# A change to a kernel

A Trainium2 kernel in raw Bass. Each change is traced through the code before it is run; then its result is given, and at the end why.

## The inputs

From the reference program:

~~~python
D_MODEL = 1024
BATCH = 1
SEQ = 1024
DEPTH = 1
DEC_BATCH = 8
DEC_SEQ = 4
PAST_LEN = 2048
PAGE_SIZE = 128
DH = 64
NSA_H = 8
NSA_KVH = 2
NSA_R = NSA_H // NSA_KVH
CMP_L = 32
CMP_S = 16
CMP_HID = 128
SEL_L = 64
SEL_N = 16
WIN = 512
SSD_H = 8
SSD_P = 64
SSD_INNER = SSD_H * SSD_P
SSD_G = 2
SSD_N = 64
SSD_CONV = 4
SSD_CONV_DIM = SSD_INNER + 2 * SSD_G * SSD_N
SSD_CHUNK = 128
DIL_PAIRS = ((128, 1), (512, 4), (2048, 16))
DIL_HG = 4
DIL_H = DIL_HG * len(DIL_PAIRS)
MEM_LEN = 256
MEM_H = 4
MEM_DH = 64
D_FF = 2816
FFN_CONV = 3
Q_BLOCK = 128
EPS = 1e-6
NEG = -1.0e30
FORCE_BONUS = 1.0e4
IN_SIZES = (NSA_H * DH, 6 * NSA_KVH * DH, 3 * NSA_H, SSD_INNER, SSD_CONV_DIM, SSD_H, 3 * DIL_H * DH, 3 * D_MODEL)
IN_COLS = sum(IN_SIZES)
kernel_name = 'hybrid_nsa_ssd_dilated_decoder_step'
~~~

The reference program's inputs, by name, type and shape:

~~~text
x_prompt: float32 [1, 1024, 1024]
x_sample: float32 [8, 4, 1024]
cache_nsa_kv: float32 [1, 160, 128, 4, 2, 64]
cache_nsa_win: float32 [1, 8, 512, 2, 2, 64]
state_ssm: float32 [1, 8, 8, 64, 64]
state_ssd_conv: float32 [1, 8, 3, 768]
cache_dil_w128: float32 [1, 8, 128, 2, 4, 64]
cache_dil_w512: float32 [1, 8, 512, 2, 4, 64]
cache_dil_w2048: float32 [1, 8, 2048, 2, 4, 64]
cache_mem_kv: float32 [1, 8, 256, 2, 4, 64]
state_ffn_conv: float32 [1, 8, 2, 5632]
page_table: int32 [8, 16]
mem_prompt: float32 [1, 256, 1024]
norm_g: float32 [1, 6, 1024]
w_in: float32 [1, 1024, 7968]
nsa_pe: float32 [1, 2, 32, 64]
nsa_cmp_w1: float32 [1, 2, 2048, 128]
nsa_cmp_w2: float32 [1, 2, 128, 64]
ssd_conv_w: float32 [1, 4, 768]
ssd_conv_b: float32 [1, 768]
ssd_dt_bias: float32 [1, 8]
ssd_a_log: float32 [1, 8]
ssd_d: float32 [1, 8]
ssd_norm_g: float32 [1, 512]
w_br_a: float32 [1, 512, 1024]
w_br_b: float32 [1, 512, 1024]
w_br_c: float32 [1, 256, 1024]
w_out: float32 [1, 1024, 1024]
mem_norm_g: float32 [1, 1024]
w_mq: float32 [1, 1024, 256]
w_mkv: float32 [1, 1024, 512]
w_mo: float32 [1, 256, 1024]
ffn_w_up: float32 [1, 1024, 5632]
ffn_conv_w: float32 [1, 3, 5632]
ffn_conv_b: float32 [1, 5632]
ffn_w_down: float32 [1, 2816, 1024]
~~~

## The kernel

This version passes the check below. Parts that the changes do not touch are left out, as marked.

~~~python
from contextlib import ExitStack
import numpy as np
import concourse.bass as bass
from concourse import mybir
F32 = mybir.dt.float32
I32 = mybir.dt.int32
ALU = mybir.AluOpType
ACT = mybir.ActivationFunctionType
AX = mybir.AxisListType
P = 128
D = 1024
DK = D // P
# ... lines 13 to 25 left out
WIN = 512
# ... lines 27 to 33 left out
MEM = 256
# ... lines 35 to 39 left out
NCMP = (PAST + DT - CMP_L) // CMP_S + 1
NCMP_P = (SEQ - CMP_L) // CMP_S + 1
NSEL = -(-(PAST + DT) // SEL_L)
C_Q = 0
C_KV = C_Q + NSA_H * DH
C_GATE = C_KV + 6 * KVH * DH
C_Z = C_GATE + 3 * NSA_H
# ... lines 47 to 71 left out
        return self.sems[-1]
def clear(nc, pool):
    for sem in Stage.used:
        pool.sem_clear(sem)
        nc.release_semaphore(sem)
    Stage.used = []
def stand(eng, aside):
    eng.sem_inc(aside, 1)
def wide(ap, n):
    return ap.unsqueeze(2).broadcast_to([ap.shape[0], ap.shape[1], n])
class Lane:
    def __init__(self, steps, pe=None, act=None, dve=None, pool=None, sp=None):
        self.steps = steps
        self.pe, self.act, self.dve, self.pool, self.sp = pe, act, dve, pool, sp
def together(nc, *plan):
    order = sorted((start + (k + 0.5) * length / lane.steps, i)
                   for i, (lane, start, length) in enumerate(plan) for k in range(lane.steps))
    def turns(eng, programs, early=False):
        own = [program(eng) if program else iter(()) for program in programs]
        if early:
            for program in own:
                next(program, None)
        for _, i in order:
            next(own[i], None)
        done = object()
        while own:
            own = [program for program in own if next(program, done) is not done]
    with nc.Block() as block:
        @block.tensor
        def _(pe):
            turns(pe, [lane.pe for lane, _, _ in plan])
        @block.scalar
        def _(act):
            turns(act, [lane.act for lane, _, _ in plan])
        @block.vector
        def _(dve):
            turns(dve, [lane.dve for lane, _, _ in plan])
        @block.gpsimd
        def _(pool):
            clear(nc, pool)
            turns(pool, [lane.pool for lane, _, _ in plan], True)
        @block.sync
        def _(sp):
            turns(sp, [lane.sp for lane, _, _ in plan], True)
class Dense:
    RING = 4
    def __init__(self, nc, st, u_T, ins, proj, graw, parts):
        self.u_T, self.proj, self.graw, self.parts = u_T, proj, graw, parts
        self.third = TOK // 3
        self.w = st.sb("w", [P, 2, max(DK * (n if kind == "proj" else 2 * P) for kind, _, n in parts)])
        self.ob = st.sb("ob", [P, self.RING, max(n if kind == "proj" else self.third for kind, _, n in parts)])
        self.ps = [st.ps(f"ps{i}", [P, 512]) for i in range(2)]
        self.w_in = [st.sem("w0_in"), st.sem("w1_in")]
        self.product = st.sem("product")
        self.copied = [st.sem("copied_even"), st.sem("copied_odd")]
# ... lines 127 to 134 stand in the diff
            self.landed.append(landed[i % 2])
        self.taken = 0
    def view(self, i):
        kind, _, n = self.parts[i]
        if kind == "proj":
            return self.w[:, i % 2, 0:DK * n].rearrange("p (k n) -> p k n", n=n)
        return self.w[:, i % 2, 0:DK * 2 * P].rearrange("p (k b n) -> p k b n", b=2, n=P)
    def chunk(self, u):
        i, j = self.units[u]
        kind, _, n = self.parts[i]
        return -(-n // 4) if kind == "proj" and TILES[j][1] == NS else None
    def shape(self, u):
        i, j = self.units[u]
        kind, _, n = self.parts[i]
        if self.chunk(u):
            return P, self.chunk(u)
        return (TILES[j][1], n) if kind == "proj" else (P, self.third)
    def stores(self, u):
        return 2 if self.chunk(u) and self.parts[self.units[u][0]][2] % 4 else 1
    def stored_by(self, s, n_units):
        return 16 * sum(self.stores(u) for u in range(s, n_units, self.RING))
    def load(self, sp, i):
        kind, a, n = self.parts[i]
        if kind == "proj":
            sp.dma_start(self.view(i), self.w_k[:, :, a:a + n]).then_inc(self.w_in[i % 2], 16)
        else:
            for x in range(2):
                m, b = divmod(a + x, 3)
                sp.dma_start(self.view(i)[:, :, x, :], self.w_gate[:, :, b, m * P:(m + 1) * P]).then_inc(self.w_in[i % 2], 16)
    def store(self, sp, u):
        i, j = self.units[u]
        kind, a, n = self.parts[i]
        rows, cols = self.shape(u)
        sp.wait_ge(self.copied[u % 2], u // 2 + 1)
        if self.chunk(u):
            wide_ones = 4 if n % 4 == 0 else 3
            out = self.proj[SEQ:TOK, a:a + wide_ones * cols].rearrange("t (c j) -> c t j", j=cols)
            sp.dma_start(out, self.ob[0:wide_ones * NS, u % self.RING, 0:cols]).then_inc(self.stored[u % self.RING], 16)
            if n % 4:
                sp.dma_start(self.proj[SEQ:TOK, a + 3 * cols:a + n],
                             self.ob[3 * NS:P, u % self.RING, 0:n - 3 * cols]).then_inc(self.stored[u % self.RING], 16)
        elif kind == "proj":
            r0 = TILES[j][0]
            sp.dma_start(self.proj[r0:r0 + rows, a:a + n], self.ob[0:rows, u % self.RING, 0:n]).then_inc(self.stored[u % self.RING], 16)
        else:
            x, c = divmod(j, 3)
            m, b = divmod(a + x, 3)
            sp.dma_start(self.graw[b, m * P:(m + 1) * P, c * self.third:(c + 1) * self.third],
                         self.ob[:, u % self.RING, 0:self.third]).then_inc(self.stored[u % self.RING], 16)
# ... lines 184 to 190 stand in the diff
        def pe_program(pe):
            for u in range(lo, hi):
                i, j = self.units[u]
                kind, a, n = parts[i]
# ... lines 195 to 201 stand in the diff
                for k in range(DK):
                    if self.chunk(u):
                        for c in range(4):
                            c0, c1 = c * cols, min((c + 1) * cols, n)
                            mm = pe.matmul(self.ps[u % 2][c * NS:(c + 1) * NS, 0:c1 - c0], self.u_T[:, k, SEQ:TOK],
                                           self.view(i)[:, k, c0:c1], start=(k == 0), stop=(k == DK - 1))
                    elif kind == "proj":
                        r0 = TILES[j][0]
                        mm = pe.matmul(self.ps[u % 2][0:rows, 0:cols], self.u_T[:, k, r0:r0 + rows], self.view(i)[:, k, :],
                                       start=(k == 0), stop=(k == DK - 1))
                    else:
                        x, c = divmod(j, 3)
                        mm = pe.matmul(self.ps[u % 2][:, 0:cols], self.view(i)[:, k, x, :], self.u_T[:, k, c * third:(c + 1) * third],
                                       start=(k == 0), stop=(k == DK - 1))
                    if k < DK - 1:
                        yield
                mm.then_inc(self.product, 1)
                yield
        def copy_out(eng, copy, sides):
            for u in range(lo, hi):
                for _ in range(DK - 1):
                    yield
                if u % 2 in sides:
                    rows, cols = self.shape(u)
                    eng.wait_ge(self.product, u + 1)
                    if u >= ring:
                        eng.wait_ge(self.stored[u % ring], self.stored_by(u % ring, u))
                    narrow = self.chunk(u) and 4 * cols - parts[self.units[u][0]][2]
                    if narrow:
                        copy(self.ob[3 * NS:P, u % ring, 0:cols - narrow], self.ps[u % 2][3 * NS:P, 0:cols - narrow])
                        rows = 3 * NS
                    copy(self.ob[0:rows, u % ring, 0:cols], self.ps[u % 2][0:rows, 0:cols]).then_inc(self.copied[u % 2], 1)
                yield
        def act_program(act):
            return copy_out(act, act.copy, on_act)
        def dve_program(dve):
            return copy_out(dve, dve.tensor_copy, [side for side in range(2) if side not in on_act])
# ... lines 239 to 253 stand in the diff
                    yield
            self.store(sp, hi - 1)
            if settle:
                yield
                self.written(sp, hi)
        return Lane(DK * n_units, pe_program, act_program, dve_program, None, sp_program)
def front_lanes(nc, st, ins, outs, u_T, x_rows, ident, ident_in, copied):
    RING = 4
    cols = 2 * DG * DH
    tiles = [(r0, m, x_rows(t), u_T, 0) for t, (r0, m) in enumerate(TILES)]
    n, own = len(tiles), len(tiles) + MEM // P
    xt = st.sb("x", [P, RING, D])
    junk = st.sb("junk", [P, D])
    ss = st.sb("ss", [P, 4, 2])
    grow = st.sb("grow", [DK, 2, P])
    gcol = st.sb("gcol", [P, 2, DK])
    m_T = st.sb("m_T", [P, DK, MEM])
    w = st.sb("w", [P, DK, cols])
    rows = junk[:, :].rearrange("p (t c) -> p t c", c=cols)
    ps = st.ps("ps", [P, 4, P])
    gain_in, gain_turned, gain_ready = st.sem("gain_in"), st.sem("gain_turned"), st.sem("gain_ready")
    x_in, w_in = [st.sem(f"x_in{i}") for i in range(RING)], st.sem("w_in")
    squared, meaned, rooted, scaled = st.sem("squared"), st.sem("meaned"), st.sem("rooted"), st.sem("scaled")
    turned, product, kv_copied, stored = st.sem("turned"), st.sem("product"), st.sem("kv_copied"), st.sem("stored")
    tiles += [(t * P, P, ins["mem_prompt"][0, t * P:(t + 1) * P, :], m_T, 1) for t in range(MEM // P)]
    first, second = range(n), range(n, own)
    def pe_tiles(pe, ts):
        for t in ts:
            m = tiles[t][1]
            for j in range(2):
                pe.wait_ge(scaled, 2 * t + 2)
                if t or j:
                    pe.wait_ge(copied, 2 * t + j)
                for k in range(4):
                    mm = pe.transpose(ps[:, k, 0:m], xt[0:m, t % RING, (4 * j + k) * P:(4 * j + k + 1) * P], ident[0:m, 0:m])
                mm.then_inc(turned, 1)
                yield
    def pe_norm(pe):
        pe.wait_ge(ident_in, 16)
        pe.wait_ge(gain_in, 32)
        for i in range(2):
            mm = pe.transpose(ps[:, i, 0:DK], grow[:, i, :], ident[0:DK, 0:DK])
        mm.then_inc(gain_turned, 1)
        pe.wait_ge(gain_ready, 1)
        yield from pe_tiles(pe, first)
    def pe_memory(pe):
        yield from pe_tiles(pe, second)
        pe.wait_ge(w_in, 16)
        pe.wait_ge(copied, 2 * own)
        for t in range(MEM // P):
            if t >= 1:
                pe.wait_ge(kv_copied, t)
            for k in range(DK):
                mm = pe.matmul(ps[:, :, :].rearrange("p a b -> p (a b)")[:, 0:cols], m_T[:, k, t * P:(t + 1) * P], w[:, k, :],
                               start=(k == 0), stop=(k == DK - 1))
                if k < DK - 1:
                    yield
            mm.then_inc(product, 1)
            yield
    def root(act, t):
        m, s = tiles[t][1], t % 2
# ... lines 315 to 322 left out
    def load(eng, t):
        eng.dma_start(xt[0:tiles[t][1], t % RING, :], tiles[t][2]).then_inc(x_in[t % RING], 16)
    def act_tiles(act, ts):
        for t in ts:
            if t >= 1 and t - 1 + RING < own:
                act.wait_ge(turned, 2 * t)
                load(act, t - 1 + RING)
            if t + 1 < own:
# ... lines 331 to 333 left out
    def act_norm(act):
        root(act, 0)
        yield from act_tiles(act, first)
# ... lines 337 to 347 left out
    def dve_tiles(dve, ts):
        for t in ts:
            r0, m, _, out_T, g = tiles[t]
            if t + 1 < own:
# ... lines 352 to 357 left out
    def dve_norm(dve):
# ... lines 359 to 362 left out
        yield from dve_tiles(dve, first)
    def dve_memory(dve):
        yield from dve_tiles(dve, second)
        for t in range(MEM // P):
            for k in range(DK - 1):
                yield
            dve.wait_ge(product, t + 1)
            dve.tensor_copy(rows[:, t, :], ps[:, :, :].rearrange("p a b -> p (a b)")[:, 0:cols]).then_inc(kv_copied, 1)
            yield
    def sp_norm(sp):
        load(sp, 0)
# ... lines 374 to 376 left out
        for t in range(1, RING):
            load(sp, t)
# ... lines 379 to 389 left out
def cache_moves(ins, proj, outs):
# ... lines 391 to 405 left out
    for g, (w, d) in enumerate(DIL):
# ... lines 407 to 432 left out
def nsa_prompt_lane(nc, st, ins, proj, kc_T, vc, oa_T, ident):
# ... lines 434 to 469 left out
    def units(i):
# ... lines 471 to 478 left out
        for part in sorted(sel + win + [("cmp", 0, n_cmp(i), TX + 8 * (PT - 1 - i), CX, 4)], key=lambda x: x[1] - x[2]):
            m = part[2] - part[1]
            for unit in out:
                col, last = unit[-1]
                at = col + last[2] - last[1]
                if at + m <= 512:
                    unit.append((at, part))
                    break
            else:
                out.append([(0, part)])
# ... lines 489 to 499 left out
    for r, i in steps:
        unit0.append(unit0[-1] + len(units(i)))
        group0.append(group0[-1] + len(blocks(i)))
    def n_units(s):
        return len(units(steps[s][1])) if s < n else 0
    def n_groups(s):
        return len(blocks(steps[s][1]))
    def sections(s):
        return max(n_units(s + 2), n_pairs(s), 3)
# ... lines 509 to 520 left out
    def pe_program(pe):
        def turn(group, parts):
            if group >= 2:
                pe.wait_ge(copied[group % 2], group // 2)
            for at, src in enumerate(parts):
                mm = pe.transpose(T[group % 2][0:src.shape[1], at, :], src, ident[:, :])
            mm.then_inc(turned, 1)
        def score(s, j):
# ... lines 529 to 533 left out
            parts = units(i)[j]
            for at, (col, (kind, a, b, _, _, _)) in enumerate(parts):
                for g in range(KVH):
                    d = slice(g * DH, (g + 1) * DH)
                    keys = kc[d, a:b] if kind == "cmp" else k_T[d, 0 if kind == "sel" else 1, a:b]
                    mm = pe.matmul(S[g][:, col:col + b - a], q_T[d, r, i * P:(i + 1) * P], keys, start=True, stop=True)
                    if at == len(parts) - 1:
# ... lines 541 to 546 left out
        def values(s, j):
# ... lines 548 to 552 left out
            for at, (c, m, b, t) in enumerate(pairs):
                for g in range(KVH):
                    d = slice(g * DH, (g + 1) * DH)
                    mm = pe.matmul(O[s % 2][d, :], vcs[0:m, d] if b is None else v[:, b, t, d],
# ... lines 557 to 566 left out
        for s in range(2):
            for j in range(n_units(s)):
                score(s, j)
            yield
        before = []
        for s in range(n):
            for j in range(sections(s)):
                for x in pair_of(s, j):
                    turn_probs(s, x)
                if j < n_units(s + 2):
# ... lines 577 to 590 left out
    def copy_preps(eng, side):
        for group, (_, _, _, out) in enumerate(preps):
# ... lines 593 to 603 left out
    def act_program(act):
# ... lines 605 to 622 left out
        for s in range(n):
            for j in range(sections(s)):
# ... lines 625 to 629 left out
                if whole_at(s, j) is not None:
# ... lines 631 to 635 left out
    def dve_program(dve):
        def bias(s, j):
# ... lines 638 to 643 left out
            parts = units(i)[j]
            for g in range(KVH):
                dve.wait_ge(scores, 2 * u + g + 1)
                for at, (col, (kind, a, b, c0, p0, top)) in enumerate(parts):
# ... lines 648 to 677 left out
        for s in range(2):
            for j in range(n_units(s)):
# ... lines 680 to 684 left out
        for s in range(n):
            for j in range(sections(s)):
# ... lines 687 to 690 left out
                if j < n_units(s + 2):
                    bias(s + 2, j)
                    if j == n_units(s + 2) - 1:
# ... lines 694 to 704 left out
        for _ in range(len(preps) + 2):
# ... lines 706 to 716 left out
    def sp_program(sp):
        def load_raw(p):
            kind, x, a, _ = preps[p]
# ... lines 720 to 722 left out
            for g in range(1 if kind == "k" else KVH):
                c, m = (C_KV + (2 + 2 * x) * P, P) if kind == "k" else (C_Q + (g * NSA_R + x) * DH, DH)
# ... lines 725 to 753 left out
def dil_prompt_lane(nc, st, ins, proj, o_dil, od_T, ident):
# ... lines 755 to 821 left out
    def pe_program(pe):
        def turn(group, parts):
            if group >= 2:
                pe.wait_ge(copied[group % 2], group // 2)
            for i, src in enumerate(parts):
# ... lines 827 to 850 left out
        def values(s):
# ... lines 852 to 858 left out
            for e, tile in enumerate(keys):
# ... lines 860 to 871 left out
        for x, pair in enumerate(pairs):
# ... lines 873 to 905 left out
    def act_program(act):
# ... lines 907 to 920 left out
        for x, pair in enumerate(pairs):
# ... lines 922 to 931 left out
    def dve_program(dve):
# ... lines 933 to 964 left out
        for x, pair in enumerate(pairs):
# ... lines 966 to 992 left out
        for _ in range(NP + 1):
            yield
        for a, _ in pairs:
# ... lines 996 to 1002 left out
    def sp_program(sp):
# ... lines 1004 to 1014 left out
        def store(n):
            g, pair = ROUNDS[n]
            sp.wait_ge(out_made, PT * (n + 1))
            sp.dma_start(od_T[g, pair], out[:, n % 2, :]).then_inc(stored, 16)
            for ps, ts, rows in folded(o_dil[g, 0:SEQ, pair, 2 * DH:DCOL], dilation(n)):
                sp.dma_start(rows, stat[ps, n % 2, ts, :]).then_inc(stored, 16)
# ... lines 1021 to 1026 left out
        for _ in range(NP + 1):
            yield
        for s, _ in pairs:
# ... lines 1030 to 1034 left out
            if t == 2 and n >= 1:
                store(n - 1)
# ... lines 1037 to 1044 left out
        store(NR - 1)
# ... lines 1046 to 1048 left out
def compress_lane(nc, st, ins, proj, kc_T, vc, ident, written):
# ... lines 1050 to 1078 left out
    SUB = 7
# ... lines 1080 to 1086 left out
    def sp_program(sp):
        def load(n, part):
            if n >= 2:
                sp.wait_ge(packs, n - 1)
            for j in part:
                page = sp.value_load(pages[0:1, n * NPAGES + j:n * NPAGES + j + 1],
                                     min_val=0, max_val=ins["cache_nsa_kv"].shape[1] - 1)
                src = ins["cache_nsa_kv"][0, bass.ds(page, 1)].rearrange("o (c l) s h d -> (o c) l (s h d)", l=CMP_S)
                sp.dma_start(rows[j * per_page:(j + 1) * per_page, n % 2], src[:, :, 0:cols]).then_inc(rows_in[n % 2], 16)
# ... lines 1096 to 1100 left out
        load(0, range(NPAGES))
        yield
        yield
        for n in range(seqs):
            for i in range(SUB):
                if n == 0 and i < 4:
                    load(1, range(NPAGES * i // 4, NPAGES * (i + 1) // 4))
                x = n if i < 2 else n + 1
                part = (i + SUB - 2) % SUB
                if 2 <= x + 1 < DB:
                    load(x + 1, range(NPAGES * part // SUB, NPAGES * (part + 1) // SUB))
                elif x + 1 == DB and part == 0:
# ... lines 1113 to 1239 left out
def ssd(nc, ins, outs, proj, y_b, ident, beside):
    NH2 = SH // SG
    CH = PT
    IDX = dict(dA=0, nac=8, eac=16, dt=24, wend=32, dec=40)
    NSM = 44
    with Stage(nc, "ssd") as st:
# ... lines 1246 to 1293 left out
        def col(name, c=None):
            lo = IDX[name]
            n = NH2 if name == "dec" else SH
            return small[:, :, lo:lo + n] if c is None else small[:, c, lo:lo + n]
# ... lines 1298 to 1302 left out
        def setup_sp(sp):
# ... lines 1304 to 1309 left out
            for i, name in enumerate(("ssd_dt_bias", "ssd_a_log", "ssd_d")):
# ... lines 1311 to 1332 left out
        def over(ap):
# ... lines 1334 to 1351 left out
        def setup_dve(dve):
# ... lines 1353 to 1356 left out
            link(1, dve.tensor_tensor(t3[0], small[:, :, 0:SH], over(vec[:, 0, :]), ALU.add))
# ... lines 1358 to 1361 left out
            link(4, dve.scalar_tensor_tensor(col("dA"), col("dt"), -1.0, over(vec[:, 1, :]), ALU.mult, ALU.mult))
# ... lines 1363 to 1421 left out
        squared, meaned, rooted, normed = st.sem("squared"), st.sem("meaned"), st.sem("rooted"), st.sem("normed")
# ... lines 1423 to 1425 left out
        def cs(m, slot, name):
            lo = IDX[name]
            return cur[0:m, slot, lo:lo + (NH2 if name == "dec" else SH)]
# ... lines 1429 to 1440 left out
        def load_x(sp, n):
            slot = n % 2
            for k in range(SCONV):
# ... lines 1444 to 1446 left out
                elif n == 0:
# ... lines 1448 to 1610 left out
        def dve_chunk(dve, n, slot, m, sample):
# ... lines 1612 to 1649 left out
            dve.scalar_tensor_tensor(yout[0:m, slot, :], y[0:m, :], ss[0:m, 3:4], gn[0:m, :], ALU.mult, ALU.mult).then_inc(normed, 1)
# ... lines 1651 to 1654 left out
        def sp_program(sp):
            def store(n):
                r0, m = TILES[n]
                sp.wait_ge(normed, n + 1)
                sp.dma_start(y_b[r0:r0 + m, :], yout[0:m, n % 2, :]).then_inc(stored[n % 2], 16)
            yield
            for n in range(CH + 1):
                yield
                if n >= 1:
                    store(n - 1)
# ... lines 1665 to 1668 left out
            store(CH)
# ... lines 1670 to 1734 left out
        together(nc, *beside, (setup, 0.085, 0.085), (front, 0.145, 0.675), (scan, 0.22, 0.675), (last, 0.9, 0.08))
def nsa_sample_lane(nc, st, ins, proj, kc_T, vc, o_cmp, o_sel, o_win, ident):
# ... lines 1737 to 1785 left out
    units = [[(0, NCMP, 0), (NCMP, DT, c_win), (NCMP + DT, DT, c_new)], [(0, WIN, c_old)]]
    units += [[(0, 512, c_sel + 512 * i)] for i in range(PAST // 512)]
    adds = sum(len(u) for u in units)
# ... lines 1789 to 1793 left out
    def store(eng, b, seqs):
        for br, o in enumerate((o_cmp, o_win, o_sel)):
            for j in seqs:
                for h in range(KVH):
                    r0, c, n = j * RS + h * NSA_R * DT, h * NSA_R * DH, SEQ + (b * BS + j) * DT
                    eng.dma_start(o[n:n + DT, c:c + NSA_R * DH].rearrange("t (r d) -> r t d", d=DH),
                                  out[r0:r0 + NSA_R * DT, br, h * DH:(h + 1) * DH]).then_inc(stored, 16)
# ... lines 1801 to 1806 left out
    def load_k(eng, n, part, parts):
        for i in range((NPG + 1) * part // parts, (NPG + 1) * (part + 1) // parts):
# ... lines 1809 to 1833 left out
    def pe_program(pe):
        def turn(g, parts):
            if g >= 2:
                pe.wait_ge(copied[g % 2], n_on(g % 2, g - 2))
            for dst, src in parts:
                mm = pe.transpose(dst, src, ident[0:src.shape[0], 0:src.shape[0]])
            mm.then_inc(turned, 1)
        for _ in range(LEAD):
            yield
        pe.wait_ge(const_in, 48)
        for b in range(NB):
# ... lines 1845 to 1861 left out
            for u in range(len(units)):
                done = sum(len(x) for x in units[:max(0, u - 1)])
                if b * len(units) + u >= 2:
                    pe.wait_ge(biased, b * adds + done if u >= 2 else b * adds - (len(units[-1]) if u == 0 else 0))
# ... lines 1866 to 1884 left out
            for x, tiles in enumerate(prob_groups):
                pe.wait_ge(exped, b * 3 + (2 if x == 0 else 3))
                turn(g, [(T[g % 2][0:tile_keys[t], i, :], sc[:, tile_col[t]:tile_col[t] + tile_keys[t]]) for i, t in enumerate(tiles)])
# ... lines 1888 to 1894 left out
            for br, tiles in enumerate(([20], [16, 17, 18, 19, 21], list(range(NPG)) + [22])):
                for t in tiles:
                    for j in range(BS):
# ... lines 1898 to 1900 left out
                        elif t == 20:
# ... lines 1902 to 1926 left out
    def act_program(act):
        def exp(b, br):
            lo, hi = branch[br]
            act.wait_ge(shifted, b * 3 + br + 1)
            act.activation(sc[:, lo:hi], sc[:, lo:hi], ACT.Exp, bias=stat[:, 1, br:br + 1], scale=DH ** -0.5,
                           accum_out=stat[:, 2, br:br + 1]).then_inc(exped, 1)
        def load_v(b, part):
            for x in range(V_STEP * part, min(V_STEP * (part + 1), BS * (NPG + 1))):
# ... lines 1935 to 1947 left out
        for _ in range(LEAD):
            yield
        for b in range(NB):
            if b >= 1:
                act.wait_ge(pv, b)
            for k in range(BEFORE_PV):
# ... lines 1954 to 1957 left out
                if k == BS * KG + 2 + len(units) + REST:
# ... lines 1959 to 1964 left out
            store(act, b, range(BS if b + 1 < NB else BS // 2))
            yield
        act.wait_ge(stored, 16 * 3 * BS * KVH * NB)
    def dve_program(dve):
        for _ in range(LEAD):
# ... lines 1970 to 1972 left out
        for b in range(NB):
            for k in range(BS * KG + 1):
                if b >= 1 and k < BS * KG:
                    dve.wait_ge(scores, b * len(units))
# ... lines 1977 to 1983 left out
            def bias(u):
                dve.wait_ge(scores, b * len(units) + u + 1)
                for c, m, dst in units[u]:
                    dve.tensor_tensor(sc[:, dst:dst + m], S[u % 2][:, c:c + m], tab[:, dst:dst + m], ALU.add).then_inc(biased, 1)
            def shift(br, done):
                lo, hi = branch[br]
                dve.wait_ge(biased, b * adds + done)
                link(dve.tensor_reduce(stat[:, 0, br:br + 1], sc[:, lo:hi], AX.X, ALU.max))
# ... lines 1992 to 2004 left out
            for u in range(2, len(units)):
# ... lines 2006 to 2048 left out
    def sp_program(sp):
# ... lines 2050 to 2056 left out
        for b in range(NB):
# ... lines 2058 to 2079 left out
            if b + 1 == NB:
                sp.wait_ge(normalised, b + 1)
                store(sp, b, range(BS // 2, BS))
            yield
    return Lane(LEAD + NB * (BEFORE_PV + NPG // 4 + 1), pe_program, act_program, dve_program, pool_program, sp_program)
def dil_sample_lanes(nc, st, ins, proj, o_dil, od_s, ident):
# ... lines 2086 to 2215 left out
    def pe_program(pe):
        for g in range(NG):
            n = segs(g)
            for s in range(STEPS):
# ... lines 2220 to 2224 left out
                elif s == 4:
# ... lines 2226 to 2228 left out
                elif B <= s < B + PAIRS:
# ... lines 2230 to 2254 left out
    def dve_program(dve):
# ... lines 2256 to 2260 left out
        for g in range(NG):
            x = g % 2
            for s in range(STEPS):
# ... lines 2264 to 2270 left out
                elif s == 1:
# ... lines 2272 to 2279 left out
                elif s == 3:
# ... lines 2281 to 2286 left out
                elif s == 5:
# ... lines 2288 to 2297 left out
                elif s == B + PAIRS:
# ... lines 2299 to 2357 left out
def merge_branches(nc, ins, proj, graw, o_cmp, o_sel, o_win, oa_T, od_s, od_T, y_b, ident, lse, gates, o_T, mix_T, taps, w_out, w_out_in, early):
# ... lines 2359 to 2362 left out
    UNITS = [("spread", g) for g in range(NG)]
# ... lines 2364 to 2368 left out
    with Stage(nc, "mix") as st:
# ... lines 2370 to 2377 left out
        part = st.sb("part", [P, 2, 2, third])
# ... lines 2379 to 2394 left out
        def load_block(sp, m):
            s = m % 2
            for b, (lo, hi) in enumerate(ranges):
                if b == 0:
                    for g in range(KVH):
                        sp.dma_start(wb[g * DH:(g + 1) * DH, s, lo:hi, :], w_a[g, :, :, m * P:(m + 1) * P]).then_inc(w_in[s], 16)
                else:
                    sp.dma_start(wb[:, s, lo:hi, :], branches[b][:, :, m * P:(m + 1) * P]).then_inc(w_in[s], 16)
                sp.dma_start(gate[:, s, b, :], graw[b, m * P:(m + 1) * P, :]).then_inc(g_in[s], 16)
        def bank_free(eng, u):
            if u >= BANKS:
                kind, x = UNITS[u - BANKS]
                eng.wait_ge(dict(spread=weighed, turn=copied, branch=weighted)[kind], x + 1)
        def bank_of(kind, x):
            return UNITS.index((kind, x)) % BANKS
        with nc.Block() as block:
            @block.sync
            def _(sp):
# ... lines 2413 to 2431 left out
                for m in range(2, DK):
                    sp.wait_ge(weighted, 9 * (m - 1))
                    load_block(sp, m)
                    for load in early[m - 2:m - 1]:
                        load(sp)
# ... lines 2437 to 2440 left out
            def _(pe):
# ... lines 2442 to 2450 left out
                def turn(u, x):
# ... lines 2452 to 2455 left out
                    elif x == n:
                        pe.wait_ge(summed_d, 5)
                        blocks, rows = [d_in[:, 0, k, :] for k in range(2)], NS
                    elif x == n + 1:
# ... lines 2460 to 2464 left out
                    for i, block_ in enumerate(blocks):
                        mm = pe.transpose(B4[u % BANKS][:, i, 0:rows], block_, ident[0:rows, 0:rows])
                    mm.then_inc(turned, 1)
                for u, (kind, x) in enumerate(UNITS[:U0]):
                    bank_free(pe, u)
                    (spread_weights if kind == "spread" else turn)(u, x)
# ... lines 2471 to 2473 left out
                for m in range(DK):
                    s = m % 2
                    pe.wait_ge(w_in[s], 64 * (m // 2 + 1))
                    for c in range(3):
                        for b, (lo, hi) in enumerate(ranges):
                            u = U0 + 9 * m + 3 * c + b
                            bank_free(pe, u)
                            for k in range(lo, hi):
                                mm = pe.matmul(B[u % BANKS][:, 0:third], wb[:, s, k, :], o_T[:, k, c * third:(c + 1) * third],
                                               start=(k == lo), stop=(k == hi - 1))
                            mm.then_inc(branch_made, 1)
            @block.scalar
            def _(act):
                for i, o in enumerate((o_cmp, o_sel, o_win)):
# ... lines 2488 to 2493 left out
                for x, (k0, k, r0, m) in enumerate(places):
# ... lines 2495 to 2507 left out
            def _(dve):
# ... lines 2509 to 2523 left out
                for m in range(DK):
                    s = m % 2
                    dve.wait_ge(gated, 3 * (m + 1))
                    for c in range(3):
                        cols = slice(c * third, (c + 1) * third)
                        out, i = mix_T[:, m, cols], 3 * m + c
                        for b in range(3):
# ... lines 2531 to 2534 left out
                            dve.tensor_tensor(out if b == 0 else part[:, i % 2, b - 1, :], gate[:, s, b, cols],
                                              B[u % BANKS][:, 0:third], ALU.mult).then_inc(weighted, 1)
                        dve.wait_ge(weighted, 3 * i + 2)
                        dve.tensor_tensor(out, out, part[:, i % 2, 0, :], ALU.add).then_inc(merged, 1)
                        dve.wait_ge(weighted, 3 * i + 3)
                        dve.wait_ge(merged, 2 * i + 1)
                        dve.tensor_tensor(out, out, part[:, i % 2, 1, :], ALU.add).then_inc(merged, 1)
# ... lines 2542 to 2564 left out
def project_down(nc, lhs_T, weight, gain_row, x_rows, out_rows, ident, rows_out):
# ... lines 2566 to 2569 left out
    with Stage(nc, "down") as st:
# ... lines 2571 to 2581 left out
        parts = len(cuts) - 1
        w_in = [st.sem(f"w_in{i}") for i in range(parts)]
        product, squared, meaned, rooted = st.sem("product"), st.sem("squared"), st.sem("meaned"), st.sem("rooted")
# ... lines 2585 to 2590 left out
        def store(sp, i):
            t = order[i]
            sp.wait_ge(added, i + 1)
            if t == SAMPLES:
                sp.dma_start(chunks(out_rows(t)), y[:, i % 2, 0:C]).then_inc(stored[i % 2], 16)
            else:
                sp.dma_start(out_rows(t), y[:, i % 2, :]).then_inc(stored[i % 2], 16)
        with nc.Block() as block:
            @block.sync
            def _(sp):
                for i in range(parts):
# ... lines 2602 to 2606 left out
                for i, t in enumerate(order):
# ... lines 2608 to 2613 left out
                    if i >= 1:
                        store(sp, i - 1)
                store(sp, n - 1)
# ... lines 2617 to 2619 left out
            def _(pe):
# ... lines 2621 to 2631 left out
                for part in range(parts):
                    pe.wait_ge(w_in[part], 16)
                    for k in range(cuts[part], cuts[part + 1]):
                        for i in range(FIRST):
                            mm = block_of(i, k)
                            if k == blocks - 1:
                                mm.then_inc(product, 1)
                for i in range(FIRST, n):
# ... lines 2640 to 2643 left out
                    mm.then_inc(product, 1)
# ... lines 2645 to 2650 left out
            def _(act):
                def square(i):
                    act.wait_ge(product, i + 1)
# ... lines 2654 to 2667 left out
            def _(dve):
# ... lines 2669 to 2675 left out
                for i, t in enumerate(order):
# ... lines 2677 to 2691 left out
            def _(pool):
                clear(nc, pool)
                for i, t in enumerate(order):
# ... lines 2695 to 2702 left out
def ffn_up(nc, ins, outs, u_T, g_T, w, w_in, taps, ident, moved, rows_out):
# ... lines 2704 to 2713 left out
    cut = SEQ - 3 * quarter
# ... lines 2715 to 2721 left out
    def after(p, x):
        return NP + ORDER.index((p, x)) + 1
    with Stage(nc, "ffn") as st:
# ... lines 2725 to 2734 left out
        ready = st.sem("ready")
        product, st_turned, st_copied = st.sem("product"), st.sem("state_turned"), st.sem("state_copied")
# ... lines 2737 to 2749 left out
        def bank(p, x):
            return ps[ORDER.index((p, x)) % RING]
        def added(it, slot, name):
            return n_of(it, slot, NA, NA + ADDS.index(name) + 1)
# ... lines 2754 to 2767 left out
        with nc.Block() as block:
            @block.sync
            def _(sp):
                for slot in range(2):
                    load_state(sp, slot, slot)
                with sp.Fori(0, NB // 2 - 1) as it:
                    for slot in range(2):
                        sp.wait_ge(product, n_of(it, slot, NP, 2 * NP))
# ... lines 2776 to 2782 left out
            def _(pe):
# ... lines 2784 to 2790 left out
                def block_products(it, slot):
                    pe.wait_ge(w_in[slot], it * 48 + 48)
                    for i, (p, x) in enumerate(ORDER):
# ... lines 2794 to 2807 left out
                        mm.then_inc(product, 1)
# ... lines 2809 to 2813 left out
                pe.sem_inc(product, NP)
# ... lines 2815 to 2827 left out
            def _(act):
                def hold(it, slot):
                    act.wait_ge(summed, added(it, slot, "C12 s") - NA)
                    for x in range(2):
                        act.wait_ge(product, n_of(it, slot, NP, after("P1", x)))
# ... lines 2833 to 2854 left out
            def _(dve):
# ... lines 2856 to 2862 left out
                def made(it, slot, p, x):
                    dve.wait_ge(product, n_of(it, slot, NP, after(p, x)))
# ... lines 2865 to 2914 left out
                def gate(it, slot):
                    dve.wait_ge(convolved, n_of(it, slot, 6, 18))
                    for i, (out, cs) in enumerate(parts_of(it * 2 + slot, 0)):
# ... lines 2918 to 2938 left out
                dve.wait_ge(ready, 2)
# ... lines 2940 to 2950 left out
            def _(pool):
                clear(nc, pool)
                def weights(it, slot):
                    pool.wait_ge(w_in[slot], it * 48 + 48)
                    pool.wait_ge(product, n_of(it, slot, NP, after("P3", 1) - NP))
# ... lines 2956 to 2968 left out
                def gate(it, slot):
                    for i, (out, cs) in enumerate(parts_of(it * 2 + slot, 1)):
# ... lines 2971 to 2974 left out
                for slot in range(2):
                    pool.memset(h[:, slot, :, 0:pad], 0.0).then_inc(ready, 1)
# ... lines 2977 to 2992 left out
def tail(nc, ins, g_T, u_T, up_w, up_in, w_out_in, keys_in, x_first, mem_kv, x_rows, x2, gain_cols, gain_rows, ident):
# ... lines 2994 to 2996 left out
    with Stage(nc, "tail") as st:
# ... lines 2998 to 3042 left out
        turned_c, copied_c, scored, shift_steps, shifted, exped, normed = (
            st.sem(x) for x in ("turned_c", "copied_c", "scored", "shift_steps", "shifted", "exped", "normed"))
# ... lines 3045 to 3114 left out
        first = Lane(1, first_pe, None, first_dve, first_pool, first_sp)
# ... lines 3116 to 3329 left out
        def a_pe(pe):
            for t in range(PT):
# ... lines 3332 to 3334 left out
                elif t >= 2:
# ... lines 3336 to 3435 left out
        def c_pe(pe):
            for t in range(PT):
# ... lines 3438 to 3452 left out
                pe.wait_ge(normed, t + 1)
# ... lines 3454 to 3469 left out
        def c_dve(dve):
            for t in range(PT):
# ... lines 3472 to 3484 left out
                dve.tensor_tensor(probs[:, :, :], probs[:, :, :], wide(stat[:, 3, :], MEM), ALU.mult).then_inc(normed, 1)
# ... lines 3486 to 3601 left out
        together(nc, (lane_x, 0, 1.3), (lane_k, 0.06, 0.3), (first, 0.0, 0.4), (memory, 1.0, 1.0), (lane_a, 0.15, 8), (lane_b, 1.15, 8), (lane_c, 2.15, 8),
                 (lane_d, 3.2, 8))
OUTS = [
    ("y_prompt", (1, SEQ, D)), ("y_sample", (DB, DT, D)),
    ("nsa_kv_prompt", (1, 1, SEQ, 4, KVH, DH)), ("nsa_kv_sample", (1, DB, DT, 4, KVH, DH)),
    ("nsa_win_prompt", (1, 1, WIN, 2, KVH, DH)), ("nsa_win_sample", (1, DB, WIN, 2, KVH, DH)),
    ("ssm_prompt", (1, 1, SH, SP, SN)), ("ssm_sample", (1, DB, SH, SP, SN)),
    ("ssd_conv_prompt", (1, 1, SCONV - 1, SCD)), ("ssd_conv_sample", (1, DB, SCONV - 1, SCD)),
    ("dil128_prompt", (1, 1, 128, 2, DG, DH)), ("dil128_sample", (1, DB, 128, 2, DG, DH)),
    ("dil512_prompt", (1, 1, 512, 2, DG, DH)), ("dil512_sample", (1, DB, 512, 2, DG, DH)),
    ("dil2048_prompt", (1, 1, 2048, 2, DG, DH)), ("dil2048_sample", (1, DB, 2048, 2, DG, DH)),
    ("mem_kv_prompt", (1, 1, MEM, 2, DG, DH)),
    ("ffn_conv_prompt", (1, 1, 2, 2 * DFF)), ("ffn_conv_sample", (1, DB, 2, 2 * DFF)),
]
def decoder_step(nc, ins, outs):
    nc.disable_value_cache = True
    Stage.used = []
    def scratch(name, shape):
        return nc.dram_tensor(name, shape, F32).ap()
    proj = scratch("proj", [TOK, C_MG])
    kc_T, vc = scratch("kc_T", [DB + 1, P, P]), scratch("vc", [DB + 1, P, P])
    o_cmp, o_sel, o_win = (scratch(n, [TOK, NSA_H * DH]) for n in ("o_cmp", "o_sel", "o_win"))
    y_b = scratch("y_b", [TOK, SIN])
    o_dil = scratch("o_dil", [len(DIL), TOK, 2, DCOL])
    moved = nc.alloc_semaphore("caches_moved")
    const = Stage(nc, "const")
    ident = const.sb("ident", [P, P])
    lse = const.sb("lse", [P, len(TILES), len(DIL), DG])
    gates = const.sb("gates", [NS, 3 * NSA_H])
    ident_in = nc.alloc_semaphore("ident_in")
    x_p = ins["x_prompt"][0]
    x_s = ins["x_sample"].rearrange("b t d -> (b t) d")
    def x_rows(t):
        r0, m = TILES[t]
        return x_p[r0:r0 + m, :] if t < PT else x_s
    def gain(i):
        return ins["norm_g"][0, i].rearrange("(k p) -> k p", p=P)
    mem_kv = outs["mem_kv_prompt"][0, 0].rearrange("m s h d -> m (s h d)")
    x2 = scratch("x2", [TOK, D])
    def rows(a):
        return lambda t: a[TILES[t][0]:TILES[t][0] + TILES[t][1], :]
    def y_rows(t):
        r0, m = TILES[t]
        return outs["y_prompt"][0, r0:r0 + m, :] if t < PT else outs["y_sample"].rearrange("b t d -> (b t) d")
    g_row = ins["norm_g"][0]
    moves, kept = cache_moves(ins, proj, outs)
    oa_T = scratch("oa_T", [NSA_R, P, SEQ])
    od_T = scratch("od_T", [len(DIL), 2, P, SEQ])
    od_s = scratch("od_s", [len(DIL), DB, DT * DG, DH])
    graw = scratch("graw", [3, D, TOK])
    with Stage(nc, "mixer") as part:
        u_T = part.sb("u_T", [P, DK, TOK])
        parts = [("proj", C_Q + i * (C_Z // 4), C_Z // 4) for i in range(4)]
        parts += [("proj", C_DIL + i * ((C_MG - C_DIL) // 8), (C_MG - C_DIL) // 8) for i in range(8)]
        parts += [("proj", C_Z + i * ((C_DIL - C_Z) // 4), (C_DIL - C_Z) // 4) for i in range(4)]
        parts += [("gate", q, P) for q in range(0, 3 * DK, 2)]
        with Stage(nc, "d") as d_st:
            dense = Dense(nc, d_st, u_T, ins, proj, graw, parts)
# ... lines 3660 to 3666 stand in the diff
                together(nc, (dense.lane(72, (), settle=False), 0, 1),
                         (nsa_sample_lane(nc, own, ins, proj, kc_T, vc, o_cmp, o_sel, o_win, ident), 0.01, 0.97))
            with Stage(nc, "dilp") as own, Stage(nc, "dils") as own_s:
                prompt = dil_prompt_lane(nc, own, ins, proj, o_dil, od_T, ident)
                scores, values = dil_sample_lanes(nc, own_s, ins, proj, o_dil, od_s, ident)
                together(nc, (dense.lane(36, settle=False), 0, 1), (prompt, 0.08, 0.9),
                                                  (scores, 0.05, 0.66), (values, 0.3, 0.67))
            ssd(nc, ins, outs, proj, y_b, ident, [(dense.lane(36, settle=False), 0, 1)])
            with Stage(nc, "nsap") as own:
                together(nc, (dense.lane(36), 0, 1), (nsa_prompt_lane(nc, own, ins, proj, kc_T, vc, oa_T, ident), 0.08, 0.92),
                         (branch_weights_lane(nc, own, proj, o_dil, lse, gates), 0.3, 0.3),
                         (copies_lane(kept + moves, moved), 0, 1))
    with Stage(nc, "feed") as part:
        g_T = part.sb("g_T", [P, FFK, TOK])
        taps = part.sb("taps", [P, 4, 2 * (DFF // P)])
        w_out_in = [nc.alloc_semaphore(f"w_out_in{i}") for i in range(4)]
        up_in = [nc.alloc_semaphore(f"up_w_in{i}") for i in range(2)]
        rows_out = nc.alloc_semaphore("ffn_rows_out")
        keys_in, x_first = nc.alloc_semaphore("keys_in"), [nc.alloc_semaphore(f"x_first{i}") for i in range(2)]
        def early_rows(eng):
            eng.dma_start(g_T[:, 2 * DK + 5, 0:D // 4], x_s.rearrange("t (c j) -> c t j", c=4)).then_inc(x_first[1], 16)
            eng.dma_start(g_T[:, 2 * DK, 0:D], x_rows(0)).then_inc(x_first[0], 16)
        def early_keys(eng):
            for b in range(DB):
                at = b % 2 * MEM * 2
                raw = g_T[:, 2 * DK + 1 + b // 2, at:at + MEM * 2].rearrange("p (t c) -> p t c", c=DG * DH)
                load_memory(eng, ins, raw, b, 0, keys_in)
        with Stage(nc, "gates") as inner:
            o_T = inner.sb("o_T", [P, OK, TOK])
            merge_branches(nc, ins, proj, graw, o_cmp, o_sel, o_win, oa_T, od_s, od_T, y_b, ident, lse, gates, o_T, g_T[:, 0:DK, :], taps,
                           g_T[:, DK:2 * DK, 0:D], w_out_in, (early_keys, early_rows))
        with Stage(nc, "up") as inner:
            u_T = inner.sb("u_T", [P, DK, TOK])
            up_w = inner.sb("up_w", [P, 2, DK, 2, P])
            tail(nc, ins, g_T, u_T, up_w, up_in, w_out_in, keys_in, x_first, mem_kv, x_rows, rows(x2), (gain(2), gain(4)), (g_row[1], g_row[3]), ident)
            ffn_up(nc, ins, outs, u_T, g_T, up_w, up_in, taps, ident, moved, rows_out)
        project_down(nc, g_T, ins["ffn_w_down"][0], g_row[5], rows(x2), y_rows, ident, rows_out)
    with nc.Block() as block:
        @block.gpsimd
        def _(pool):
            clear(nc, pool)
        @block.scalar
        def _(act):
            act.wait_ge(moved, 16 * (len(moves) + len(kept) + len(LATE) * (DFF // P // 2)))
def constants():
    f = np.float32
    p = np.arange(P)[:, None]
    def banded(dist, most=None):
        return np.where((dist >= 0) & (dist <= (SEQ if most is None else most)), dist, BIG).astype(f)
    causal = banded(p + (PT - 1) * P - np.arange(SEQ)[None])
    window = banded(p + WIN - np.arange(P)[None], WIN - 1)
    cmp = banded(p - (CMP_L - 1) + CMP_S * (P // CMP_S * (PT - 1) - np.arange(NCMP_P)[None]))
    own = p - np.arange(P)[None]
    dil = []
    for w, d in DIL:
        per, reach = SEQ // d, w // d
        both = banded(p + P - np.arange(2 * P)[None], reach)
        inside = banded(np.where(p // per == np.arange(P)[None] // per, own, -1), reach)
# ... lines 3725 to 3749 left out
    _, t, h = (a.reshape(-1, 1) for a in np.indices((DB, DT, DG)))
    jj, tt = np.arange(P)[None], np.arange(DT)[None]
    dils = []
    for k, (w, d) in enumerate(DIL):
# ... lines 3754 to 3775 left out
def kernel(**inputs):
# ... lines 3777 to 3780 left out
    for name, a in list(inputs.items()) + list(constants().items()):
        a = np.ascontiguousarray(a)
        arrays[name] = a
        ins[name] = nc.dram_tensor(name, a.shape, mybir.dt.from_np(a.dtype), kind="ExternalInput").ap()
    for name, shape in OUTS:
        outs[name] = nc.dram_tensor(f"out_{name}", shape, F32, kind="ExternalOutput").ap()
# ... lines 3787 to 3789 left out
~~~

## The check

Each version is built for the chip and then run in the instruction-level simulator with its race detector on. The run must end, and the outputs must be finite and agree with the reference within bounds. A version can fail by a data race, a semaphore race, a deadlock, NaN or inf, wrong values, a read of memory that it has not written, or a refusal by the build. The simulator fills memory that was never written with NaN and refuses most reads of bytes that still belong to an earlier tile.

## Change 1, to the kernel above

~~~diff
--- before.py
+++ after.py
@@ -127,8 +127,13 @@
         self.stored = [st.sem(f"stored{i}") for i in range(self.RING)]
         self.w_k = ins["w_in"][0].rearrange("(k p) n -> p k n", p=P)
         self.w_gate = ins["w_in"][0, :, C_MG:COLS].rearrange("(k p) (b n) -> p k b n", p=P, b=3)
-        self.units = [(i, j) for i, (kind, _, _) in enumerate(parts) for j in range(9 if kind == "proj" else 6)]
-        self.first = [self.units.index((i, 0)) for i in range(len(parts))]
+        own = [[(i, j) for j in range(9 if kind == "proj" else 6)] for i, (kind, _, _) in enumerate(parts)]
+        PAIRED = 4
+        self.units = [u for j in range(PAIRED) for u in (own[0][j], own[1][j])] + own[0][PAIRED:] + own[1][PAIRED:]
+        self.units += [u for part in own[2:] for u in part]
+        self.loaded_from = [[], [], *([u for u in range(len(self.units)) if self.units[u] == own[i - 1][1]] for i in range(2, len(parts)))]
+        self.loaded_from[2] = [self.units.index(own[1][PAIRED])]
+        self.over = [max(u for u, (i, _) in enumerate(self.units) if i == part) + 1 for part in range(len(parts))]
         landed, self.landed = [0, 0], []
         for i, (kind, _, _) in enumerate(parts):
             landed[i % 2] += 16 * (1 if kind == "proj" else 2)
@@ -184,7 +189,7 @@
     def written(self, sp, n_units):
         for s in range(self.RING):
             sp.wait_ge(self.stored[s], self.stored_by(s, n_units))
-    def lane(self, n_units, on_act=(0,), ready=None, settle=True):
+    def lane(self, n_units, on_act=(0,), ready=None, settle=True, follows=False):
         lo, hi = self.taken, self.taken + n_units
         self.taken = hi
         parts, third, ring = self.parts, self.third, self.RING
@@ -195,7 +200,7 @@
                 rows, cols = self.shape(u)
                 if j == 0:
                     pe.wait_ge(self.w_in[i % 2], self.landed[i])
-                if ready is not None and i == 0:
+                if ready is not None and i <= 1:
                     pe.wait_ge(ready, 2 * (j + 1))
                 if u >= 2:
                     pe.wait_ge(self.copied[u % 2], u // 2)
@@ -239,15 +244,15 @@
         def sp_program(sp):
             if lo == 0:
                 self.load(sp, 0)
-            else:
+                self.load(sp, 1)
+            elif not follows:
                 self.written(sp, lo)
             yield
             for u in range(lo, hi):
-                i, j = self.units[u]
-                if j == 1 and i + 1 < len(parts):
-                    if i >= 1:
-                        sp.wait_ge(self.product, self.first[i])
-                    self.load(sp, i + 1)
+                for i in range(2, len(parts)):
+                    if u in self.loaded_from[i]:
+                        sp.wait_ge(self.product, self.over[i - 2])
+                        self.load(sp, i)
                 if u > lo:
                     self.store(sp, u - 1)
                 for _ in range(DK):
@@ -3660,7 +3665,7 @@
             with Stage(nc, "front") as own_f, Stage(nc, "cmp") as own:
                 normed = own_f.sem("normed")
                 norm, memory = front_lanes(nc, own_f, ins, outs, u_T, x_rows, ident, ident_in, normed)
-                together(nc, (norm, 0, 0.09), (dense.lane(36, ready=normed), 0.015, 0.885),
+                together(nc, (norm, 0, 0.16), (dense.lane(18, ready=normed, settle=False), 0.015, 0.225), (dense.lane(18, follows=True), 0.24, 0.66),
                          (compress_lane(nc, own, ins, proj, kc_T, vc, ident, lambda sp: dense.written(sp, 27)), 0.09, 0.91),
                          (memory, 0.25, 0.3))
             with Stage(nc, "nsas") as own:
~~~

### Trace

1. Hunks in order.
- Hunk 1, `Dense.__init__`: `self.units` gets a new order, `self.first` goes, and `loaded_from` and `over` appear. It touches weight slots `w[:, i % 2]`, `ps[u % 2]`, `ob[u % 4]` and the counts of `product`, `copied`, `stored`.
- Hunk 2: `lane` gains `follows=False`.
- Hunk 3: the `ready` wait covers parts 0 and 1.
- Hunk 4, `sp_program`: parts 0 and 1 load at once, `written(sp, lo)` is skipped if `follows`, and later loads follow `loaded_from`/`over`.
- Hunk 5: the 36-unit dense lane becomes two 18-unit lanes in one `together`, and `norm` stretches from 0.09 to 0.16.

2. Order of units, by hand. Units 0..7 are (0,0),(1,0),(0,1),(1,1),(0,2),(1,2),(0,3),(1,3). Units 8..12 are (0,4)..(0,8), and 13..17 are (1,4)..(1,8). Part 2 is 18..26 and part 3 is 27..35. So `over` = 13, 18, 27, 36, and so on. `loaded_from[2]` is first [3] (own[1][1]) and is replaced by [13]. `loaded_from[3]` = [19], `loaded_from[4]` = [28].

3. Is a weight slot overwritten while in use? Part 2 goes to slot 0 at u=13 behind `sp.wait_ge(self.product, self.over[i - 2])`, that is product >= 13, and units 0..12 include all of part 0. Part 3 goes to slot 1 at u=19 behind product >= 18, which is all of part 1. Part 4 at u=28 waits for 27. Parts 0 and 1 are the first users of slots 0 and 1. The `product` increments hang on the matmuls themselves, so those waits close the question.

4. Do the weights land before use? At j == 0, PE waits `self.w_in[i % 2]` for `self.landed[i]`: 16 for unit 0, 16 on the other semaphore for unit 1, 32 for unit 18, 32 for unit 27. Each semaphore's second DMA is issued after product shows that the first one's data was used, so no two in-flight loads share one.

5. Does `u_T` exist when read? (0,0) and (1,0) wait for ready >= 2, (0,1) and (1,1) for 4, (0,8) for 18, (1,4) for 10. All units of parts 0 and 1 are in the lane that gets `ready=normed`. The second lane has no wait, but it follows unit 12 on PE, which waited for 18 (all nine tiles). Whether PE meets each wait after the transposes that feed it depends on the step count of `norm`, which is left out; with 18 steps, tile j's last transposes fall near 0.013 + 0.018j, before unit 2j at about 0.0154 + 0.025j.

6. PSUM and the output ring. PE waits `copied[u % 2] >= u // 2`, which is parity-based and independent of which part a unit has. The chunked units of parts 0 and 1 are now 12 (even, ScalarE) and 17 (odd, VectorE). With C_Z = 512 + 768 + 24 = 1304, n = 326, chunk = 82, and 326 % 4 = 2, so `stores` gives 2 for both. `stored_by` computes this from `units`, so the sums follow the new order.

7. How do the two dense lanes interleave? `order` sorts by `start + (k + 0.5) * length / lane.steps`. Each has DK*18 = 144 steps. The first lane's turns lie in (0.015, 0.240) and the second's in (0.240, 0.900). So each engine gives the first lane exactly 144 turns, then the second 144. Anything a program emits beyond its turns comes in the final `while own:` loop, after every planned turn.

8. PE: seven yields in the k loop plus one after `mm.then_inc(self.product, 1)` make 8 per unit, 144 in all. The 144th `next` ends on the yield after unit 17, so all matmuls are emitted. `copy_out` has 7 + 1 yields per unit too, and unit 17's copy comes before its last yield. Both finish in their turns.

9. SP: `turns(sp, ..., True)` gives one early `next`. For the first lane it loads parts 0 and 1 and stops at the first `yield`; for the second, `elif not follows` skips `written`, so it just stops there. Then each unit u does its loads, `self.store(sp, u - 1)` if u > lo, and 8 yields. Turn 1 enters u=0, turn 9 enters u=1, turn 137 enters u=17 and emits store(16), and turn 144 stops at the eighth yield of u=17. `self.store(sp, hi - 1)`, store(17), needs a 145th `next`.

10. Who gives the 145th? Only the `while own:` loop, after all turns of the second lane on SP. Does the second lane emit store(17) itself? For u=18, `if u > lo:` is 18 > 18, false. So on the SP queue the stores run ..., 16, 18, 19, ..., 34, then 17, then 35.

11. Does anything need store(17) earlier? Unit 21 is odd, so VectorE copies it after `eng.wait_ge(self.stored[u % ring], self.stored_by(u % ring, u))`: stored[1] >= 16*(stores of 1, 5, 9, 13, 17) = 16*(1+1+1+1+2) = 96. Without store(17) the semaphore stands at 64. The only later increments on stored[1] come from stores 21, 25 and on.

12. Can store(21) go out first? On SP at u=22, `sp.wait_ge(self.copied[u % 2], u // 2 + 1)` asks copied[1] >= 11, which is unit 21's copy. VectorE stands at stored[1] >= 96 before that copy. SP stands in the wait for unit 21, with store(17) behind it in program order. The two waits hold each other. `dense.written(sp, 27)` in the compress lane, placed in left-out lines, also sits on SP and would need unit 17 as well if met before the tail.

13. Remaining places. `stored` for units 18, 19, 20 asks stored[2], stored[3], stored[0] up to units 14, 15, 16, all emitted, so the run does get as far as unit 21. No new operand shapes appear, and SBUF does not grow. The printed code no longer uses `self.first`.

14. Weighing. Weights, `u_T`, PSUM and ring accounting hold on the printed lines. The emission of store(17) after the second lane's stores is fixed by the generator counts, not by timing, so the cycle VectorE (unit 21 copy) -> SP store(17) -> SP store(21) -> VectorE is met on every schedule. The forecast is a deadlock early in the front stage.

Verdict before the run: it deadlocks (chance of passing: 3 in 100).

### Result

The version deadlocked.

~~~text
DeadlockException: Deadlock detected!
simulate(): machine quiescent with 41 timeline(s) still parked — deadlock:
  core 0 I-1629: parked on SemWait { wait: SyncWait { sync_type: semaphore, id: 140, ant_name: Some("cmp_outs_copied"), wait_mode: sem_ge_imm, wait_value: Some(5), wait_reg: None }, receive_overhead_ns: 4 }
  core 0 I-1997: parked on SemWait { wait: SyncWait { sync_type: semaphore, id: 108, ant_name: Some("d_stored1"), wait_mode: sem_ge_imm, wait_value: Some(96), wait_reg: None }, receive_overhead_ns: 7 }
  core 0 I-2187: parked on SemWait { wait: SyncWait { sync_type: semaphore, id: 130, ant_name: Some("cmp_rows_in0"), wait_mode: sem_ge_imm, wait_value: Some(768), wait_reg: None }, receive_overhead_ns: 8 }
  core 0 I-3303: parked on SemWait { wait: SyncWait { sync_type: semaphore, id: 106, ant_name: Some("d_copied_odd"), wait_mode: sem_ge_imm, wait_value: Some(11), wait_reg: None }, receive_overhead_ns: 0 }
  core 0 I-775: parked on SemWait { wait: SyncWait { sync_type: semaphore, id: 134, ant_name: Some("cmp_copied_act"), wait_mode: sem_ge_imm, wait_value: Some(13), wait_reg: None }, receive_overhead_ns: 29 }
[cut]
~~~

## Trying a fix

Steps 9 to 12 found it: d_stored1 at 96 is unit 21's copy awaiting store(17), and d_copied_odd at 11 is SP's store(21) ahead of store(17). The following lane must emit store(17) on its first turn, and the lane before it must leave that store out.

~~~diff
--- before.py
+++ after.py
@@ -254,9 +254,10 @@
                         sp.wait_ge(self.product, self.over[i - 2])
                         self.load(sp, i)
-                if u > lo:
+                if u > lo or follows:
                     self.store(sp, u - 1)
                 for _ in range(DK):
                     yield
-            self.store(sp, hi - 1)
+            if hi == self.taken:
+                self.store(sp, hi - 1)
             if settle:
                 yield
~~~

Both front lanes exist before together runs, so self.taken is 36: the first skips its tail store and the second emits store(17) at u = 18, before store(21). Later lanes are built one per together, so each keeps its tail store, and every unit is stored once. The stored totals stay as stored_by counts them. The remaining risk is a fault beyond unit 21, likely in left-out compress or memory lines; its weight is small. Chance of passing: 88 in 100.

The patched version passed the check.

The run confirms the reordered stores: it ended with outputs within bounds. The patch cures the fault and keeps the paired units and both 18-unit lanes. No run tested either of its two edits alone, and the patched version was not run on a chip. It gives up some safety: `hi == self.taken` drops a lane's last store whenever another lane is built before `together`, even if that lane lacks `follows=True`. The printed calls hold no such case.

## Why change 1 failed

The deciding rule comes from the code: `together` gives each lane its planned turns and leaves all further work to the closing `while own:` loop, so a store placed after a lane's last `yield` can fall behind a later lane's waits in the same queue. Before the change one 36-unit lane held these units, and unit 17's store was issued inside its loop, at u=18. A chip should hang too: the Trainium skill, in "Debugging Trainium Hangs", names unsatisfiable semaphore waits as a cause.

The trace in hindsight. The forecast was right, by the true cause; steps 9 to 12 decided it.

Step 5 is false in one figure: "about 0.0154 + 0.025j" should be about 0.0158 + 0.025j, and unit 2j is (0,j) only to j = 4; (0,8) is unit 12, near 0.166, still after tile 8's transposes near 0.156. Step 5's step count for `norm` and step 12's place of `dense.written(sp, 27)` rested on left-out lines; no run settles either, but the patched version's pass shows the new order workable in the simulator.

To carry over. When one generator lane is split in two that run in the same round-robin plan, count each program's yields against its turns, the early one included: work beyond those turns falls to the tail, and a ring wait in the second lane may need it.
